# A change to a kernel

A Trainium2 kernel in Tile. Each change is traced through the code before it is run; then its result is given, and at the end why.

## The inputs

From the reference program:

~~~python
D_MODEL = 1024
BATCH = 1
SEQ = 1024
DEPTH = 1
PLE_DIM = 256
ATT_HEADS = 8
ATT_KV_HEADS = 2
HEAD_DIM = 64
ATT_WIDTH = ATT_HEADS * HEAD_DIM
KV_WIDTH = ATT_KV_HEADS * HEAD_DIM
WINDOW = 128
BLOCK_Q = 128
ROPE_THETA = 10000.0
RWKV_HEADS = 8
RWKV_HEAD = 64
RWKV_WIDTH = RWKV_HEADS * RWKV_HEAD
DECAY_LORA = 64
AAA_LORA = 64
GATE_LORA = 128
RWKV_GN_EPS = 64e-5
ATT_COLS = ATT_WIDTH + 2 * KV_WIDTH
SHIFT_COLS = 3 * RWKV_WIDTH + DECAY_LORA + AAA_LORA + GATE_LORA
GATE_COLS = 2 * D_MODEL
IN_WIDTH = ATT_COLS + SHIFT_COLS + GATE_COLS
N_GROUPS = 4
EXPERTS_PER_GROUP = 8
N_EXPERTS = N_GROUPS * EXPERTS_PER_GROUP
TOP_K = 2
D_EXPERT = 512
MOE_BLOCK = 256
NORM_EPS = 1e-6
NEG_INF = -1e30
kernel_name = "hybrid_swa_rwkv7_hiermoe_block"
~~~

The reference program's inputs, by name, type and shape:

~~~text
x: float32 [1, 1024, 1024]
p: float32 [1, 1, 1024, 256]
positions: int32 [1, 1024]
ln_mix: float32 [1, 1024]
w_in: float32 [1, 1024, 4608]
mu_shift: float32 [1, 1792]
w0: float32 [1, 512]
w_decay_up: float32 [1, 64, 512]
a0: float32 [1, 512]
w_aaa_up: float32 [1, 64, 512]
w_gate_up: float32 [1, 128, 512]
k_k: float32 [1, 512]
k_a: float32 [1, 512]
r_k: float32 [1, 512]
ln_x_w: float32 [1, 512]
ln_x_b: float32 [1, 512]
sinks: float32 [1, 8]
w_branch_att: float32 [1, 512, 1024]
w_branch_rwkv: float32 [1, 512, 1024]
w_out: float32 [1, 1024, 1024]
ln_moe: float32 [1, 1024]
w_group: float32 [1, 1024, 4]
b_group: float32 [1, 4]
w_expert: float32 [1, 1024, 32]
b_expert: float32 [1, 32]
w_gate_e: float32 [1, 32, 1024, 512]
w_up_e: float32 [1, 32, 1024, 512]
w_down_e: float32 [1, 32, 512, 1024]
ln_ple: float32 [1, 1024]
w_ple_gate: float32 [1, 1024, 1024]
w_ple_proj: float32 [1, 256, 1024]
ln_final: float32 [1024]
~~~

## The kernel

This version passes the check below. Parts that the changes do not touch are left out, as marked.

~~~python
import math
from contextlib import ExitStack, nullcontext
from itertools import chain
import concourse.bass as bass
import concourse.tile as tile
from concourse import mybir
from concourse._compat import with_exitstack
F32 = mybir.dt.float32
F32R = mybir.dt.float32r
I32 = mybir.dt.int32
U32 = mybir.dt.uint32
AF = mybir.ActivationFunctionType
ALU = mybir.AluOpType
AX = mybir.AxisListType
PSUM = bass.MemoryType.PSUM
DRAM = bass.MemoryType.DRAM
S = 1024
D = 1024
NT = 8
NE = 32
CAP = 88
KEEP = {"1": (29, 36, 36, 999), "0": (50, 999), "x": (0, 999)}
NOV = 24
NEC = 12
ROUTE_LAG = 8
F_FR, F_PR, F_CH, F_INV = 2, 1, 1, 2
DE = 512
M_G, M_U = 4, 4
NS = 2.0 ** 26
NEP = {"ep": 4, "eb": 5}
VEC = {}
# ... lines 32 to 36 left out
NV = _o
CA = {}
# ... lines 39 to 43 left out
NCA = _o
CB = {}
# ... lines 46 to 50 left out
NCB = _o
def _splits(c, bits, n):
    out = []
    for _ in range(n):
        m, e = math.frexp(c)
        q = math.floor(m * (1 << bits))
        p = math.ldexp(q, e - bits)
        out.append(p)
        c -= p
    return out
class Kern:
    def __init__(self, tc, a):
        self.tc, self.nc, self.a = tc, tc.nc, a
    def mm(self, out, l, r, start=True, stop=True, skip=False):
        return self.nc.tensor.matmul(out, l, r, start=start, stop=stop, skip_group_check=skip)
    def tr(self, out, in_):
        k = in_.shape[0]
        return self.nc.tensor.transpose(out, in_, self.ident[:k, :k])
    def ptile(self, tag="w", bufs=None):
        return self.ps.tile([128, 512], F32, name="ps_" + tag, tag="py" if tag == "mm2" else tag, bufs=bufs or self.psb[tag])
    def blk(self, z, name, dt=F32):
        pool, n = self.big[z]
        return pool.tile([128, 4096], dt, name=name, tag="b" + z, bufs=n)
    def split_into(self, hi, lo, raw):
        self.nc.scalar.activation(hi, raw, AF.Copy)
        self.nc.vector.tensor_sub(lo, raw, hi.bitcast(F32))
    def split(self, raw, n, tag, bufs=2, eng=None):
        nc = self.nc
        shp = list(raw.shape)
        wh = self.wp.tile(shp, F32R, name=tag + "h", tag=tag + "h", bufs=bufs)
        wl = self.wp.tile(shp, F32R, name=tag + "l", tag=tag + "l", bufs=bufs)
        nc.scalar.activation(wh, raw, AF.Copy)
        (eng or nc.vector).tensor_tensor(wl, raw, wh.bitcast(F32), op=ALU.subtract)
        return wh, wl
    def stage_a_load(self, xp, ts):
        xs = []
        for t in ts:
            x = xp.tile([128, D], F32, name="x", bufs=8)
            self.nc.sync.dma_start(x, self.a["x"][t * 128:(t + 1) * 128, :])
            xs.append(x)
        return xs
# ... lines 92 to 115 left out
    def gemm_steps(self, p, wh, wl, hh, hl, hf, nk, k0=0, k1=None):
        sl = slice(hf * 512, hf * 512 + 512)
        for k in range(k0, k1 or nk):
            self.mm(p, wh[:, k, :], hh[k][:, sl], start=(k == 0), stop=False)
            self.mm(p, wh[:, k, :], hl[k][:, sl], start=False, stop=False)
            self.mm(p, wl[:, k, :], hh[k][:, sl], start=False, stop=(k == nk - 1))
            yield
    def chunk_gemm(self, wh, wl, hh, hl, hf, nk=8, tag="mm"):
        p = self.ptile(tag)
        for _ in self.gemm_steps(p, wh, wl, hh, hl, hf, nk):
            pass
        return p
    def w_cols(self, w, c0, n=128, nk=8):
        raw = self.wp.tile([128, 8, 128], F32, name="raw", tag="raw", bufs=2)
        v = raw[:, :nk, :n]
        self.nc.sync.dma_start(v, w.rearrange("(k p) n -> p k n", p=128)[:, :, c0:c0 + n])
        return v
    def w_chunks(self, w, c0, c1, nk=8):
        for c in range(c0 // 128, c1 // 128):
            wh, wl = self.split(self.w_cols(w, c * 128, nk=nk), 128, "w")
            yield c, wh, wl
    def stage_b_rwkv(self, hh, hl):
        nc = self.nc
        for c, wh, wl in self.w_chunks(self.a["w_in"], 768, 2560):
# ... lines 140 to 142 left out
            for hf in range(2):
                p = self.chunk_gemm(wh, wl, hh, hl, hf)
                t1 = self.ep.tile([128, 512], F32, name="t1", tag="ep", bufs=NEP["ep"])
# ... lines 146 to 155 left out
    def qkv_out(self, c, hf, p):
        t1 = self.ep.tile([128, 512], F32, name="t1", tag="ep", bufs=NEP["ep"])
        self.nc.scalar.activation(t1, p, AF.Copy)
        self.nc.sync.dma_start(self.qkvd[c, :, hf * 512:hf * 512 + 512], t1)
    def stage_b_qkv(self, hh, hl, c0):
        for c, wh, wl in self.w_chunks(self.a["w_in"], c0 * 128, 768):
            for hf in range(2):
                self.qkv_out(c, hf, self.chunk_gemm(wh, wl, hh, hl, hf))
    def stage_b_gates(self, hh, hl):
# ... lines 165 to 167 left out
        for c in range(20, 36):
# ... lines 169 to 173 left out
            for hf, k0, k1 in order:
# ... lines 175 to 179 left out
                t1 = self.ep.tile([128, 512], F32, name="t1", tag="ep", bufs=NEP["ep"])
# ... lines 181 to 183 left out
    def fill(self, n):
        for _ in range(n):
            next(self.filler, None)
    def rope_tables(self, pool):
        nc = self.nc
        MAGIC = 12582912.0
        n = 256
        pi = pool.tile([128, 8], I32, name="pos_i")
        nc.sync.dma_start(pi, self.a["positions"].rearrange("(t p) -> p t", p=128))
        pf = pool.tile([128, 8], F32, name="pos_f")
        nc.vector.tensor_copy(pf, pi)
        r = pool.tile([128, 8, 32], F32, name="rp_r")
        k = pool.tile([128, 8, 32], F32, name="rp_k")
        kh = pool.tile([128, 8, 32], F32, name="rp_kh")
# ... lines 198 to 217 left out
    def att_block(self, n, ap):
# ... lines 219 to 222 left out
        def rope(p, nh, dst_add):
            v = p.rearrange("p (h s f) -> p h s f", h=nh, s=2)
            ra = ap.tile([128, 8, 2, 32], F32, name="ra", bufs=1)[:, :nh]
            rb = ap.tile([128, 8, 2, 32], F32, name="rb", bufs=1)[:, :nh]
            nc.vector.tensor_tensor(ra, v, cos[:, None, None, :].to_broadcast([128, nh, 2, 32]), op=ALU.mult)
            for s in range(2):
                nc.vector.tensor_tensor(rb[:, :, s, :], v[:, :, 1 - s, :],
                                        cs[:, n, 1 + s, None, :].to_broadcast([128, nh, 32]), op=ALU.mult)
            dst_add(ra, rb)
        qkv = ap.tile([128, 6, 128], F32, name="qkv", bufs=2)
# ... lines 233 to 236 left out
        qr = ap.tile([128, 512], F32, name="qr", bufs=1)
# ... lines 238 to 242 left out
        kr = ap.tile([128, 2, 2, 64], F32, name="kr", bufs=1)
        def kadd(ra, rb):
            f = lambda t: t.rearrange("p h s f -> p h (s f)")[:, :, None, :].to_broadcast([128, 2, 2, 64])
            nc.vector.tensor_add(kr, f(ra), f(rb))
        rope(pk[:, 0:128], 2, kadd)
        V = ap.tile([128, 128], F32, name="V", bufs=3)
# ... lines 249 to 252 left out
        qT = ap.tile([128, 4, 128], F32, name="qT", bufs=2)
# ... lines 254 to 257 left out
        kT = ap.tile([128, 2, 128], F32, name="kT", bufs=3)
# ... lines 259 to 262 left out
        sm = ap.tile([128, 4, 2, 256], F32, name="sm", bufs=1)
        mx = ap.tile([128, 8], F32, name="mx", bufs=2)
# ... lines 265 to 279 left out
        nm = ap.tile([128, 8], F32, name="nm", bufs=2)
        nc.vector.tensor_max(nm, mx, self.sinks)
        se = ap.tile([128, 8], F32, name="se", bufs=2)
# ... lines 283 to 285 left out
        den = ap.tile([128, 8], F32, name="den", bufs=2)
# ... lines 287 to 291 left out
        py = self.ptile("py")
# ... lines 293 to 295 left out
        for j in range(4):
# ... lines 297 to 301 left out
            PT = ap.tile([128, 512], F32, name="PT", bufs=2)
# ... lines 303 to 313 left out
        yT = ap.tile([128, 4, 128], F32, name="yT", bufs=1)
        nc.scalar.activation(yT.rearrange("p a b -> p (a b)"), py, AF.Copy)
        nc.sync.dma_start(self.yaT.rearrange("c p t -> p c t")[:, :, tok], yT)
    def rwkv_front(self, b, rp):
        nc = self.nc
        st = {}
        tok = slice(b * 128, b * 128 + 128)
        zr = rp.tile([128, 14, 128], F32, name="zr", bufs=1)
        nc.sync.dma_start(zr, self.zT.rearrange("c p t -> p c t")[:, :, tok])
        vs = rp.tile([128, 4, 2, 64], F32, name="vs", bufs=1)
# ... lines 324 to 328 left out
        f = lambda n: rp.tile([128, 4, 128], F32, name=n, tag="f", bufs=5)
        flat = lambda t: t.rearrange("p a b -> p (a b)")
        bc = lambda n: self.vec[:, VEC[n]][:, :, None].to_broadcast([128, 4, 128])
        xw = rp.tile([128, 128], F32, name="xw", bufs=1)
# ... lines 333 to 337 left out
        sg = f("sg")
        nc.scalar.activation(flat(sg), p, AF.Tanh, scale=0.5)
        nc.scalar.activation(flat(sg), flat(sg), AF.Identity, bias=self.one)
# ... lines 341 to 348 left out
        ex = rp.tile([128, 4, 2, 65], F32, name="ex", bufs=1)
        ei = rp.tile([128, 4, 2, 64], F32, name="ei", bufs=1)
# ... lines 351 to 354 left out
        el = rp.tile([128, 4, 2, 1], F32, name="el", bufs=3)
# ... lines 356 to 361 left out
        nn = rp.tile([128, 8], F32, name="nn", bufs=2)
# ... lines 363 to 385 left out
        bk = rp.tile([128, 4, 2, 2, 64], F32, name="bk", bufs=1)
        stk = rp.tile([128, 4, 2, 2, 128], F32, name="stk", bufs=2)
# ... lines 388 to 401 left out
        bonus = rp.tile([128, 4, 128], F32, name="bonus", bufs=2)
        nc.vector.tensor_tensor(bonus, p.rearrange("p (a b) -> p a b", a=4), v, op=ALU.mult)
        st["bonus"] = bonus
        xg = rp.tile([128, 128], F32, name="xg", bufs=2)
        nc.scalar.activation(xg, zr[:, 13, :], AF.Tanh, scale=0.5)
        nc.vector.tensor_scalar(xg, xg, 0.5, 0.5, op0=ALU.mult, op1=ALU.add)
        st["xg"] = xg
        return st
    def rwkv_pairs(self, b, st, rp):
        nc = self.nc
        bk, stk = st["bk"], st["stk"]
        ab = rp.tile([128, 2, 4, 128], F32, name="ab", bufs=2)
# ... lines 414 to 430 left out
        x = rp.tile([128, 2, 4, 64], F32, name="xd", tag="f", bufs=5)
        nc.vector.tensor_tensor(x, ab[:, :, :, 0:64], self.ca[:, CA["dm"]][:, None, None, :].to_broadcast([128, 2, 4, 64]),
                                op=ALU.mult)
        xc = rp.tile([128, 8, 16], F32, name="xc", bufs=1)
        nc.vector.tensor_reduce(xc, x.rearrange("p c j (q t) -> p (c j) t q", q=4), op=ALU.add, axis=AX.X)
        nc.sync.dma_start(dA.rearrange("cj p t -> p cj t"), xc)
        sa = rp.tile([64, 16, 16], F32, name="sa", bufs=1)
        nc.sync.dma_start(sa, dA.rearrange("cj (q s) t -> (cj q) s t", q=8))
        T = rp.tile([64, 2, 16, 16], F32, name="T16", bufs=1)
        tmp = rp.tile([64, 128], F32, name="sub", bufs=1)
# ... lines 441 to 450 left out
        dc = rp.tile([128, 16, 16], F32, name="dc", bufs=1)
        nc.sync.dma_start(dc, dT.rearrange("z cj p t -> p (z cj) t"))
        st["dc"] = dc
    def rwkv_tokmajor(self, b, st, rp):
# ... lines 455 to 457 left out
        for c in range(2):
# ... lines 459 to 461 left out
            t = rp.tile([128, 4, 128], F32, name="bkt", bufs=3)
# ... lines 463 to 465 left out
        svu = [rp.tile([128, 4, 2, 64], F32, name="svu", bufs=4) for _ in range(2)]
# ... lines 467 to 474 left out
    def rwkv_inverse(self, b, st, rp):
# ... lines 476 to 481 left out
        n = lambda name: rp.tile(shp, F32, name=name, tag="td", bufs=4)
# ... lines 483 to 494 left out
        for i in range(3):
# ... lines 496 to 499 left out
            x = n("x") if i < 2 else rp.tile(shp, F32, name="tt", bufs=2)
# ... lines 501 to 503 left out
    def rwkv_chunk(self, b, c, st, nxt, rp):
# ... lines 505 to 507 left out
            st["py"] = [self.ptile("py") for _ in range(2)]
# ... lines 509 to 523 left out
        zs = rp.tile([128, 4, 64], F32, name="zs", bufs=2)
# ... lines 525 to 532 left out
        if not last:
# ... lines 534 to 539 left out
            fc = rp.tile([128, 4, 1], F32, name="fc", bufs=2)
            nc.gpsimd.tensor_tensor(fc, el[:, :, c], eln, op=ALU.mult)
            tmp = rp.tile([128, 4, 64], F32, name="tmp", bufs=2)
# ... lines 543 to 550 left out
    def rwkv_out(self, b, st, rp):
        nc = self.nc
        fy = [p[:, :256].rearrange("p (a v) -> p a v", a=4) for p in st["py"]]
        g = lambda n: rp.tile([128, 4, 128], F32, name=n, tag="g", bufs=2)
        st8 = rp.tile([128, 8], F32, name="st8", bufs=2)
# ... lines 556 to 564 left out
        vr = rp.tile([128, 8], F32, name="vr", bufs=2)
# ... lines 566 to 585 left out
        st = sts[b]
# ... lines 587 to 598 left out
    def rwkv_first(self, sts, rp):
        st = sts[0] = self.rwkv_front(0, rp)
        self.rwkv_pairs(0, st, rp)
        self.rwkv_tokmajor(0, st, rp)
        self.rwkv_inverse(0, st, rp)
    def mixer_consts(self, cp):
        nc, a = self.nc, self.a
        self.ca = cp.tile([128, NCA], F32, name="ca")
        self.ident = cp.tile([128, 128], F32, name="ident")
        nc.sync.dma_start(self.ident, a["ca"][:, CA["ident"]])
        self.omu = cp.tile([128, 14], F32, name="omu")
        self.zlast = cp.tile([128, 14], F32, name="zlast")
        self.ha0 = cp.tile([128, 4], F32, name="ha0")
        self.nka = cp.tile([128, 4], F32, name="nka")
        self.omka = cp.tile([128, 4], F32, name="omka")
        self.wdw0 = cp.tile([128, 512], F32, name="wdw0")
        self.wa = cp.tile([128, 512], F32, name="wa")
        self.wg = cp.tile([128, 512], F32, name="wg")
        self.rkb = cp.tile([128, 4, 128], F32, name="rkb")
        self.sinks = cp.tile([128, 8], F32, name="sinks")
        self.sm = cp.tile([128, 4, 64], F32, name="s_master")
        self.one = cp.tile([128, 1], F32, name="one")
        nc.vector.memset(self.one, 1.0)
        self.mhalf = cp.tile([128, 1], F32, name="mhalf")
# ... lines 623 to 638 left out
    def common(self, ctx):
        nc, tc = self.nc, self.tc
        gp = ctx.enter_context(tc.tile_pool(name="glob", bufs=1))
        self.gp = gp
        self.vec = gp.tile([128, NV], F32, name="vec")
        nc.sync.dma_start(self.vec, self.a["vec"])
        self.eps6 = gp.tile([128, 1], F32, name="eps6")
        nc.vector.memset(self.eps6, 1e-6)
        self.epsg = gp.tile([128, 1], F32, name="epsg")
        nc.vector.memset(self.epsg, 64e-5)
        dp = ctx.enter_context(tc.tile_pool(name="dram", bufs=1, space=DRAM))
        self.zT = dp.tile([14, 128, S], F32, name="zT")
        self.qkvd = dp.tile([6, 128, S], F32, name="qkvd")
        self.dA = [dp.tile([8, 128, 16], F32, name=f"dA{i}") for i in range(2)]
        self.dT = [dp.tile([2, 8, 128, 16], F32, name=f"dT{i}") for i in range(2)]
        self.gT = dp.tile([16, 128, S], F32, name="gT")
        self.yaT = dp.tile([4, 128, S], F32, name="yaT")
        self.yrT = dp.tile([4, 128, S], F32, name="yrT")
        self.mA = dp.tile([8, 128, S], F32, name="mA")
        self.x2d = dp.tile([S, D], F32, name="x2d")
        self.h2d = dp.tile([S, D], F32, name="h2d")
        self.yb = dp.tile([2 * S, D], F32, name="yb")
        self.ovt = dp.tile([NOV * CAP, 4], F32, name="ovt")
        self.ps = ctx.enter_context(tc.tile_pool(name="ps", bufs=1, space=PSUM))
        self.psb = {"mm": 2, "w": 2, "c": 2, "py": 2, "mm2": 2}
    def mixer(self):
        tc, nc = self.tc, self.nc
        R = dict(side="right")
        self.c_w = ExitStack()
        self.wp = self.c_w.enter_context(tc.tile_pool(name="wp", bufs=1, **R))
        self.ep = self.c_w.enter_context(tc.tile_pool(name="ep", bufs=1, **R))
        c_m = ExitStack()
        self.mixer_consts(c_m.enter_context(tc.tile_pool(name="mc", bufs=1, **R)))
        hb = [self.blk("0", f"h{i}", F32R) for i in range(4)]
        hh, hl = ([hb[k // 4 * 2 + i][:, (k % 4) * S:(k % 4 + 1) * S] for k in range(8)] for i in range(2))
        with tc.tile_pool(name="xp", bufs=1) as xp:
# ... lines 675 to 684 left out
        with tc.tile_pool(name="qk", bufs=1) as ap:
            self.stage_b_qkv(hh, hl, 2)
            self.cos_sin = ap.tile([128, 8, 3, 32], F32, name="cos_sin")
# ... lines 688 to 692 left out
        with tc.tile_pool(name="rp", bufs=1) as rp:
# ... lines 694 to 700 left out
    def lazy(f):
        yield from f()
    def load_y(self, z, src, name, pool):
        hi, lo = self.blk(z, name + "h", F32R), self.blk(z, name + "l", F32R)
        y = tuple([t[:, c * S:c * S + S] for c in range(4)] for t in (hi, lo))
        for h in range(2):
            for c in range(4):
                sl = slice(c * S + h * 512, c * S + h * 512 + 512)
                t = pool.tile([128, 512], F32, name="ysp", tag="ep", bufs=NEP[pool.name])
                self.nc.sync.dma_start(t, src[c, :, h * 512:h * 512 + 512])
                self.split_into(hi[:, sl], lo[:, sl], t)
            yield y
    def branch_w(self, name, c2):
        raw = self.wp.tile([128, 4, 256], F32, name="raw", tag="raw", bufs=2)
        self.nc.sync.dma_start(raw, self.a[name].rearrange("(k p) n -> p k n", p=128)[:, :, c2 * 256:c2 * 256 + 256])
        return self.split(raw, 256, "w")
    def branch(self, name, y, br, emit, tags, pool, w=None):
# ... lines 718 to 720 left out
        for c2 in range(4):
            (wh, wl), w = w, self.branch_w(name, c2 + 1) if c2 < 3 else None
            for i in range(2):
                c = 2 * c2 + i
                cs = slice(i * 128, i * 128 + 128)
                for h in range(2):
                    g = pool.tile([128, 512], F32, name="g", tag="ep", bufs=NEP[pool.name])
# ... lines 728 to 732 left out
    def branch_a(self):
        for y in self.load_y("0", self.yaT, "ya", self.ep):
            pass
        def emit(c, h, g, p):
            self.nc.vector.tensor_tensor(g, g, p, op=ALU.mult)
            self.nc.sync.dma_start(self.mA[c, :, h * 512:h * 512 + 512], g)
        yield from self.branch("w_branch_att", y, 0, emit, ("mm",), self.ep)
    def branch_b(self, eb):
        ly = self.load_y("1", self.yrT, "yb", eb)
        next(ly)
        for _ in self.filler:
# ... lines 744 to 748 left out
        def emit(c, h, g, p):
            ma = self.ep.tile([128, 512], F32, name="ma", tag="ep", bufs=NEP["ep"])
            nc.sync.dma_start(ma, self.mA[c, :, h * 512:h * 512 + 512])
            nc.vector.tensor_tensor(g, g, p, op=ALU.mult)
            nc.vector.tensor_add(g, g, ma)
            for q in range(2):
                sl = slice(c * 256, c * 256 + 256)
                self.split_into(self.mhi[2 * h + q][:, sl], self.mlo[2 * h + q][:, sl], g[:, q * 256:q * 256 + 256])
        for _ in self.branch("w_branch_rwkv", y, 1, emit, ("mm", "c"), eb):
            pass
    def load_wo(self):
        v = self.a["w_out"].rearrange("(k p) n -> p k n", p=128)
        w = []
        for n, z in enumerate("02"):
            lo, hi = self.blk(z, f"wol{n}", F32R), self.blk(z, f"woh{n}", F32R)
            for k in range(0, 8, 2):
                sl = slice(k * 512, k * 512 + 1024)
                raw = self.wp.tile([128, 2, 512], F32, name="raw", tag="raw", bufs=2)
                self.nc.sync.dma_start(raw, v[:, k:k + 2, n * 512:n * 512 + 512])
                self.split_into(hi[:, sl], lo[:, sl], raw.rearrange("p k n -> p (k n)"))
            w.append([[t[:, k * 512:k * 512 + 512] for k in range(8)] for t in (hi, lo)])
        return w
    def mean_sq(self, pool, x, tag):
        jk = pool.tile([128, D], F32, name="jk", tag="jk", bufs=1)
        m = pool.tile([128, 1], F32, name=tag + "m", tag=tag + "m", bufs=4)
        self.nc.scalar.activation(jk, x, AF.Square, accum_out=m)
        return m
    def rsqrt1(self, pool, m, tag, f=1.0):
        V = self.nc.vector
        r = pool.tile([128, 1], F32, name=tag + "r", tag=tag + "r", bufs=2)
        s = pool.tile([128, 1], F32, name=tag + "s", tag=tag + "s", bufs=2)
# ... lines 780 to 788 left out
    def rsqrt(self, pool, m, tag, bufs=2):
        nc = self.nc
        shp = list(m.shape)
        r = pool.tile(shp, F32, name=tag + "r", tag=tag + "r", bufs=bufs)
        s = pool.tile(shp, F32, name=tag + "s", tag=tag + "s", bufs=bufs)
# ... lines 794 to 796 left out
        for _ in range(3):
# ... lines 798 to 801 left out
    def w_out(self, pool, w, rt):
        nc, a = self.nc, self.a
        tags = ("mm", "c")
        self.logits = self.ptile("py")
        sq = [pool.tile([128, 2], F32, name=f"x2q{i}") for i in range(NT)]
        xs = [[None, None] for _ in range(NT)]
        side = []
        def run():
            for g in list(side):
                if next(g, None) is None:
                    side.remove(g)
        for s in range(2 * NT):
            n, i = s // NT, s % NT
            (wh, wl), tok, sl = w[n], slice(i * 128, i * 128 + 128), slice(n * 512, n * 512 + 512)
            x = xs[i][n] = pool.tile([128, 512], F32, name="x2", bufs=10)
            nc.sync.dma_start(x, a["x"][tok, sl])
            mh, ml = self.mhi[i // 2], self.mlo[i // 2]
            p = self.ptile(tags[s % 2])
            for k in range(8):
                ms = slice(k * 256 + (i % 2) * 128, k * 256 + (i % 2) * 128 + 128)
                self.mm(p, mh[:, ms], wh[k], start=(k == 0), stop=False)
                self.mm(p, mh[:, ms], wl[k], start=False, stop=False)
                self.mm(p, ml[:, ms], wh[k], start=False, stop=(k == 7))
                run()
            nc.vector.tensor_tensor(x, x, p, op=ALU.add)
            jk = pool.tile([128, 512], F32, name="jk", tag="h2", bufs=3)
            nc.scalar.activation(jk, x, AF.Square, accum_out=sq[i][:, n:n + 1])
            nc.sync.dma_start(self.x2d[tok, sl], x)
            if n == 0:
                nc.gpsimd.tensor_scalar(sq[i][:, 0:1], sq[i][:, 0:1], NS / D, NS * 1e-6, op0=ALU.mult, op1=ALU.add)
            r = self.route_norm(pool, i, xs[i], sq[i]) if n else None
            side.append(self.route_logits(pool, rt, i, x, r, n))
        while side:
            run()
    def route_consts(self, pool, keep):
        nc, a = self.nc, self.a
        self.cb = pool.tile([128, NCB], F32, name="cb")
        nc.sync.dma_start(self.cb, a["cb"])
        self.lnm = pool.tile([128, D], F32, name="lnm")
        nc.sync.dma_start(self.lnm, a["ln_moe"][None, :].to_broadcast([128, D]))
        self.wr = pool.tile([128, 8, 36], F32, name="wr")
# ... lines 843 to 846 left out
        self.br = pool.tile([128, 36], F32, name="br")
        nc.sync.dma_start(self.br[:, 0:4], a["b_group"][None, :].to_broadcast([128, 4]))
        nc.sync.dma_start(self.br[:, 4:36], a["b_expert"][None, :].to_broadcast([128, 32]))
        self.M = keep.tile([128, NT, 2, 32], F32, name="M")
        self.pk = keep.tile([128, NT, 2], F32, name="pk")
        self.C = pool.tile([128, NT + 1, 32], F32, name="C")
        nc.vector.memset(self.C[:, 0], 0.0)
        self.val = keep.tile([128, NT, 2, 4], F32, name="val")
# ... lines 855 to 859 left out
        self.jrow = keep.tile([128, NOV], F32, name="jrow")
        nc.vector.tensor_copy(self.jrow, self.cb[:, CB["jrow"]])
        self.slots = self.ptile("py")
    def route_norm(self, pool, i, xs, sq):
        nc, V = self.nc, self.nc.vector
        m = pool.tile([128, 1], F32, name="rmm", bufs=2)
        V.scalar_tensor_tensor(m, sq[:, 1:2], NS / D, sq[:, 0:1], op0=ALU.mult, op1=ALU.add)
        r = self.rsqrt1(pool, m, "rm", None)
        for n in range(2):
            sl = slice(n * 512, n * 512 + 512)
            h = pool.tile([128, 512], F32, name="h2", tag="h2", bufs=3)
            nc.scalar.activation(h, xs[n], AF.Copy, scale=r)
            nc.gpsimd.tensor_tensor(h, h, self.lnm[:, sl], op=ALU.mult)
            nc.sync.dma_start(self.h2d[i * 128:i * 128 + 128, sl], h)
        return r
    def route_logits(self, pool, rt, i, x, r, q):
# ... lines 876 to 880 left out
        hT = pool.tile([128, 4, 128], F32, name="h2T", bufs=2)
# ... lines 882 to 891 left out
    def route_tile(self, rt, i, r, pl):
        nc, V, cb = self.nc, self.nc.vector, self.cb
        cnt = [0]
        def t(*shape):
            cnt[0] += 1
            return rt.tile([128] + list(shape), F32, name=f"ro{cnt[0]}", bufs=2)
        L = t(36)
        V.scalar_tensor_tensor(L, pl, r, self.br, op0=ALU.mult, op1=ALU.add)
        def first_max(oh, src, n):
            mx, v, vm = t(1), t(n), t(1)
            V.tensor_reduce(mx, src, op=ALU.max, axis=AX.X)
            V.scalar_tensor_tensor(v, src, mx, cb[:, CB[f"desc{n}"]], op0=ALU.is_equal, op1=ALU.mult)
            V.tensor_reduce(vm, v, op=ALU.max, axis=AX.X)
            V.tensor_scalar(oh, v, vm, None, op0=ALU.is_equal)
            return mx
        G, EL = L[:, 0:4], L[:, 4:36].rearrange("p (g e) -> p g e", g=4)
# ... lines 908 to 918 left out
        M = self.M[:, i]
# ... lines 920 to 923 left out
        for _ in range(ROUTE_LAG):
# ... lines 925 to 946 left out
        for k in range(2):
            so = rt.tile([128, CAP], F32, name="so", bufs=3)
# ... lines 949 to 951 left out
    def route(self, pool, keep):
        nc, V, cb = self.nc, self.nc.vector, self.cb
        cnt = [0]
        def t(*shape):
            cnt[0] += 1
            return pool.tile([128] + list(shape), F32, name=f"rf{cnt[0]}")
        BIG = 1e6
        tt, tmp = t(96)[:CAP], t(64)[:CAP]
        self.gidx0 = keep.tile([128, 3], I32, name="gidx0")[:CAP]
        V.tensor_scalar(self.gidx0, self.slots[:CAP, 32:35], -1.0, 0.0, op0=ALU.add, op1=ALU.max)
        V.tensor_copy(tt, self.slots[:CAP, :96])
        idx = keep.tile([128, 64], I32, name="idx")[:CAP]
        V.tensor_scalar(tmp, tt[:, 0:64], 0.0, BIG, op0=ALU.is_equal, op1=ALU.mult)
        V.scalar_tensor_tensor(idx, tt[:, 0:64], -1.0, tmp, op0=ALU.add, op1=ALU.add)
        self.sidx, self.gidx = idx[:, 0:32], idx[:, 32:64]
        self.sw = keep.tile([128, 32], F32, name="sw")[:CAP]
        V.tensor_copy(self.sw, tt[:, 64:96])
        pc = self.ptile()[:, 0:32]
        self.mm(pc, cb[:, CB["ones"]], self.C[:, NT])
# ... lines 971 to 974 left out
        self.nb = keep.tile([128, 32], F32, name="nb")
        V.tensor_reduce(self.nb, cmp, op=ALU.add, axis=AX.X)
        V.tensor_reduce(n, self.nb, op=ALU.add, axis=AX.X)
        self.nover = keep.tile([128, 1], I32, name="nover")
        V.tensor_copy(self.nover, n)
    def overflow_tables(self, mo, ov):
        V = self.nc.vector
        self.ej = ov.tile([128, NOV], I32, name="ej")
        self.ovi = ov.tile([128, 2 * NT], I32, name="ovi")
        nt = [0, None]
        def t(*shape):
            n = math.prod(shape)
            if nt[1] is None or nt[0] + n > D:
                nt[:] = 0, mo.tile([128, D], F32, name="ovt", tag="y", bufs=3)
            v = nt[1][:, nt[0]:nt[0] + n]
            nt[0] += n
            return v.rearrange("p (a b) -> p a b", a=shape[0]) if len(shape) == 2 else v
        BIG = 1e6
        nb, cur = self.nb, t(32)
        V.tensor_copy(cur, nb)
        for sft in (1, 2, 4, 8, 16):
            nx = t(32)
            V.tensor_copy(nx[:, :sft], cur[:, :sft])
            V.tensor_add(nx[:, sft:], cur[:, sft:], cur[:, :32 - sft])
            cur = nx
        ost, og, under, ej = t(32), t(2 * NT), t(2 * NT), t(NOV)
        V.tensor_sub(ost, cur, nb)
        pk, mp = self.pk.rearrange("p t k -> p (t k)"), t(2 * NT, 32)
        V.tensor_tensor(mp, self.M.rearrange("p t k e -> p (t k) e"), ost[:, None, :].to_broadcast([128, 2 * NT, 32]), op=ALU.mult)
        V.tensor_reduce(og, mp, op=ALU.add, axis=AX.X)
        V.scalar_tensor_tensor(og, og, float(CAP), pk, op0=ALU.mult, op1=ALU.add)
        V.tensor_scalar(under, pk, float(CAP), BIG, op0=ALU.is_lt, op1=ALU.mult)
        V.scalar_tensor_tensor(self.ovi, og, -float(CAP), under, op0=ALU.add, op1=ALU.add)
        je = t(NOV, 32)
        V.tensor_tensor(je, self.jrow[:, :, None].to_broadcast([128, NOV, 32]),
                        cur[:, None, :].to_broadcast([128, NOV, 32]), op=ALU.is_ge)
        V.tensor_reduce(ej, je, op=ALU.add, axis=AX.X)
        V.tensor_scalar(ej, ej, 31.0, None, op0=ALU.min)
        V.tensor_copy(self.ej, ej)
    def xt(self, mo, n):
        return mo.tile([128, 1024], F32R, name=n, tag=n, bufs=2)
    def gather(self, xg, gidx):
        self.nc.gpsimd.indirect_dma_start(out=xg, out_offset=None, in_=self.h2d[:, :],
                                          in_offset=bass.IndirectOffsetOnAxis(ap=gidx, axis=0),
                                          bounds_check=S - 1, oob_is_err=False)
    def expert_rows(self, mo, xg):
        nc = self.nc
        xh = self.xt(mo, "xh")[:, :8 * CAP].rearrange("p (k t) -> p k t", k=8)
        xl = self.xt(mo, "xl")[:, :8 * CAP].rearrange("p (k t) -> p k t", k=8)
        for q in range(2):
            p = self.ptile("c")
            for k in range(4):
                c = (4 * q + k) * 128
                self.tr(p[:, k * CAP:(k + 1) * CAP], xg[:, c:c + 128])
            f = lambda t: t[:, 4 * q:4 * q + 4, :].rearrange("p a b -> p (a b)")
            p = p[:, :4 * CAP]
            nc.scalar.activation(f(xh), p, AF.Copy)
            nc.vector.tensor_sub(f(xl), p, f(xh).bitcast(F32))
        return xh, xl
    def expert_raw(self, w, z):
        n = w.shape[1]
        raw = self.blk(z, "mraw").rearrange("p (k n) -> p k n", n=n)
        v = w.rearrange("(k p) n -> p k n", p=128)
        h = v.shape[1] // 2
        for q in range(2):
            self.rawdma = self.nc.sync.dma_start(raw[:, q * h:q * h + h, :], v[:, q * h:q * h + h, :])
        return [raw]
    def pieces(self, mo, raw, n):
        nc = self.nc
        st = 1024 // n
        src = (r[:, k0:k0 + st, :] for r in raw for k0 in range(0, r.shape[1], st))
        for k0, r in enumerate(src):
            wh = mo.tile([128, st, n], F32R, name="wh", tag="mwh", bufs=3)
            wl = mo.tile([128, st, n], F32R, name="wl", tag="mwl", bufs=3)
            nc.scalar.activation(wh, r, AF.Copy)
            nc.vector.tensor_sub(wl, r, wh.bitcast(F32))
            for i in range(st):
                yield k0 * st + i, wh[:, i, :], wl[:, i, :]
    def expert_in(self, mo, x, w, mid=None, at=4):
        xh, xl = x
        p = self.ptile("mm")[:CAP]
        for k, wh, wl in self.pieces(mo, w, DE):
            if k == at and mid:
                mid()
            self.mm(p, xh[:, k, :], wh, start=(k == 0), stop=False)
            self.mm(p, xh[:, k, :], wl, start=False, stop=False)
            self.mm(p, xl[:, k, :], wh, start=False, stop=(k == 7))
        return p
    def expert_gate(self, mo, x, w, mid=None):
        p = self.expert_in(mo, x, w, mid, M_G)
        sg = mo.tile([CAP, DE], F32, name="sg", bufs=2)
        self.nc.scalar.activation(sg, p, AF.Silu)
        return sg
    def expert_up(self, mo, x, w, sg, mid=None):
        p = self.expert_in(mo, x, w, mid, M_U)
        self.nc.vector.tensor_tensor(sg, sg, p, op=ALU.mult)
    def expert_hidden(self, mo, sg):
        nc = self.nc
        p = self.ptile("w")
        for k in range(4):
            self.tr(p[:, k * CAP:(k + 1) * CAP], sg[:, k * 128:(k + 1) * 128])
        p = p[:, :4 * CAP]
        hh = mo.tile([128, 4, CAP], F32R, name="hh", bufs=2)
        hl = mo.tile([128, 4, CAP], F32R, name="hl", bufs=2)
        fl = lambda t: t.rearrange("p a b -> p (a b)")
        nc.scalar.activation(fl(hh), p, AF.Copy)
        nc.vector.tensor_sub(fl(hl), p, fl(hh).bitcast(F32))
        return hh, hl
    def expert_down(self, mo, h, w, sidx, sw):
        nc = self.nc
        hh, hl = h
        pd = [self.ptile("py")[:CAP] for _ in range(2)]
        for k, wh, wl in self.pieces(mo, w, D):
            for n in range(2):
                sl = slice(n * 512, n * 512 + 512)
                self.mm(pd[n], hh[:, k, :], wh[:, sl], start=(k == 0), stop=False)
                self.mm(pd[n], hh[:, k, :], wl[:, sl], start=False, stop=False)
                self.mm(pd[n], hl[:, k, :], wh[:, sl], start=False, stop=(k == 3))
        y = mo.tile([128, D], F32, name="y", tag="y", bufs=3)[:CAP]
        nc.scalar.activation(y[:, 0:512], pd[0], AF.Copy, scale=sw)
        nc.vector.tensor_scalar(y[:, 512:1024], pd[1], sw, None, op0=ALU.mult)
        nc.gpsimd.indirect_dma_start(out=self.yb[:, :], out_offset=bass.IndirectOffsetOnAxis(ap=sidx, axis=0),
                                     in_=y, in_offset=None, bounds_check=2 * S - 1, oob_is_err=False)
    def overflow(self, mo, ov):
        nc, tc, a = self.nc, self.tc, self.a
        val = self.val.rearrange("p t k q -> p (t k) q")
        nov = nc.values_load(self.nover[0:1, 0:1], min_val=0, max_val=NOV - 1)
        with tc.If(nov > 0):
            self.overflow_tables(mo, ov)
            xg = mo.tile([128, D], F32, name="ovxg", tag="y", bufs=3)[:CAP]
            nc.vector.memset(xg, 0.0)
            init = mo.tile([CAP, NOV, 4], F32, name="ovinit", tag="y", bufs=3)
            nc.vector.memset(init, 1e6)
            nc.sync.dma_start(self.ovt.rearrange("(j p) q -> p j q", p=CAP), init)
            for i in range(2 * NT):
                nc.gpsimd.indirect_dma_start(
                    out=self.ovt[:, :], out_offset=bass.IndirectOffsetOnAxis(ap=self.ovi[:, i:i + 1], axis=0),
                    in_=val[:, i, :], in_offset=None, bounds_check=NOV * CAP - 1, oob_is_err=False)
            with tc.For_i(0, nov) as j:
                tab = ov.tile([CAP, 4], F32, name="ovtab")
                nc.sync.dma_start(tab, self.ovt[bass.ds(j * CAP, CAP), :])
                ti = ov.tile([CAP, 4], I32, name="ovti")
                nc.vector.tensor_scalar(ti, tab, -1.0, None, op0=ALU.add)
                ev = nc.sync.value_load(self.ej[0:1, bass.ds(j, 1)], min_val=0, max_val=NE - 1)
                def raw(n):
                    w = a[n][bass.ds(ev, 1)].rearrange("a k n -> (a k) n")
                    v = w.rearrange("(k p) n -> p k n", p=128)
                    st = 1024 // v.shape[2]
                    for k in range(0, v.shape[1], st):
                        t = mo.tile([128, 1024], F32, name="ovraw", tag="y", bufs=3).rearrange("p (k n) -> p k n", k=st)
                        nc.sync.dma_start(t, v[:, k:k + st, :])
                        yield t
                self.gather(xg, ti[:, 1:2])
                x = self.expert_rows(mo, xg)
                sg = self.expert_gate(mo, x, raw("w_gate_e"))
                self.expert_up(mo, x, raw("w_up_e"), sg)
                self.expert_down(mo, self.expert_hidden(mo, sg), raw("w_down_e"), ti[:, 0:1], tab[:, 2:3])
    def moe(self, mo, keep):
        nc, tc, a = self.nc, self.tc, self.a
        wg, wu, wd = (a[n] for n in ("w_gate_e", "w_up_e", "w_down_e"))
        order = [wg[0]]
        for e in range(NE):
            order += [wu[e]] + ([wg[e + 1]] if e + 1 < NE else []) + [wd[e]]
        raws = [(self.expert_raw(w, z), z) for w, z in zip(order[:3] + order[4:9], "1110000x")]
        n, free = [9, 0], {"0": 0, "1": 0, "x": 0}
        def raw():
            r, z = raws.pop(0)
            n[1] += 1
            if not z:
                pass
            elif n[1] > KEEP[z][free[z]]:
                free[z] += 1
            elif n[0] < len(order):
                raws.append((self.expert_raw(order[n[0]], z), z))
                n[0] += 1
            return r
        ple = self.ple_in()
        last = [0]
        def step(e):
            if free["1"] > 0 and (last[0] < 1 or e >= last[0] + 3) and (free["1"] > 2 or last[0] == 0):
                if last[0] == 0:
                    last[0] = e
                next(ple, None)
        xgs = [t[:CAP] for t in self.xgs]
        def gath(e):
            if e < NE:
                self.gather(xgs[e % 3], (self.gidx0 if e < 3 else self.gidx)[:, e:e + 1])
        for e in range(2):
            gath(e)
        with tc.tile_pool(name="ov", bufs=1) as ov:
            self.overflow(mo, ov)
        late = [mo.tile([128, D], F32, name="lraw", tag="y", bufs=3) for _ in range(3)] + self.xgs[2:]
        for k, t in enumerate(late):
            nc.sync.dma_start(t, order[3][k * 128:k * 128 + 128, :])
        raws.insert(3, ([t.rearrange("p (k n) -> p k n", k=1) for t in late], None))
        nx = {}
        def rows(e):
            nx["x"] = self.expert_rows(mo, xgs[e % 3])
            gath(e + 3)
        def hidden(e, sg):
            nx["h"] = self.expert_hidden(mo, sg)
        rows(0)
        x = nx["x"]
        sg = self.expert_gate(mo, x, raw())
        for e in range(NE):
            more = e + 1 < NE
            self.expert_up(mo, x, raw(), sg, (lambda: rows(e + 1)) if more else None)
            step(e)
            if more:
                x = nx["x"]
                nsg = self.expert_gate(mo, x, raw(), lambda: hidden(e, sg))
            else:
                hidden(e, sg)
            self.expert_down(mo, nx["h"], raw(), self.sidx[:, e:e + 1], self.sw[:, e:e + 1])
            sg = nsg
            if e == 0:
                gath(2)
            if e % 3 == 0:
                step(e)
        for _ in ple:
# ... lines 1195 to 1197 left out
        raw = self.blk("1", "ppr")
# ... lines 1199 to 1226 left out
    def ple_proj(self, i, n):
        th, tl, wh, wl = self.ple
        p = self.ptile("c")
        for k in range(2):
            t = slice(k * S + i * 128, k * S + i * 128 + 128)
            w = slice(k * D + n * 512, k * D + n * 512 + 512)
            self.mm(p, th[:, t], wh[:, w], start=(k == 0), stop=False)
            self.mm(p, th[:, t], wl[:, w], start=False, stop=False)
            self.mm(p, tl[:, t], wh[:, w], start=False, stop=(k == 1))
        self.nc.scalar.activation(self.pps[i][:, n * 512:n * 512 + 512], p, AF.Copy, scale=0.5)
    def tail_x(self, pool, mo, i):
        nc = self.nc
        tok = slice(i * 128, i * 128 + 128)
        m = pool.tile([128, 2], F32, name="rpm2", bufs=3)
        x = self.xgs[i % 6 - 3] if i % 6 >= 3 else mo.tile([128, D], F32, name="x3", tag="mwh", bufs=3)
        with self.tc.issue_after(self.yin.ins) if i else nullcontext():
            nc.sync.dma_start(x, self.x2d[tok, :])
        for q in range(2):
            sl = slice(q * 512, q * 512 + 512)
            y = mo.tile([128, 2, 512], F32, name="yin", tag="mwl", bufs=3)
            self.yin = nc.sync.dma_start(y, self.yb.rearrange("(t k) d -> t k d", k=2)[tok, :, sl])
            for k in range(2):
                nc.vector.tensor_add(x[:, sl], x[:, sl], y[:, k])
            nc.scalar.activation(y[:, 0], x[:, sl], AF.Square, accum_out=m[:, q:q + 1])
        return x, m
    def tail_front(self, pool, mo, x, m):
# ... lines 1253 to 1262 left out
        ms = pool.tile([128, 1], F32, name="rpm", bufs=2)
        nc.vector.tensor_add(ms, m[:, 0:1], m[:, 1:2])
        return x, th, tl, self.rsqrt1(pool, ms, "rp", 4.0)
    def tail_back(self, pool, mo, i, lnf, xt, pp, out):
# ... lines 1267 to 1270 left out
        m = pool.tile([128, 3], F32, name="rfm2", bufs=2)
# ... lines 1272 to 1274 left out
        for n, (c0, w, tag) in enumerate(parts):
            sl = slice(c0, c0 + w)
            p = self.ptile(tag)[:, :w]
            for j, (k, wh, wl) in enumerate(self.pg):
                ks = slice(k * 128, k * 128 + 128)
                self.mm(p, th[:, ks], wh[:, sl], start=(j == 0), stop=False)
                self.mm(p, th[:, ks], wl[:, sl], start=False, stop=False)
                self.mm(p, tl[:, ks], wh[:, sl], start=False, stop=(j == 7))
            sg = mo.tile([128, 512], F32, name="psg", tag="sg", bufs=2)[:, :w]
            nc.scalar.activation(sg, p, AF.Tanh, scale=r)
            nc.vector.scalar_tensor_tensor(sg, sg, 1.0, pp[:, sl], op0=ALU.add, op1=ALU.mult)
            nc.vector.tensor_add(x[:, sl], x[:, sl], sg)
            nc.scalar.activation(sg, x[:, sl], AF.Square, accum_out=m[:, n:n + 1])
            if last:
                (nc.gpsimd if n == 2 else nc.vector).tensor_tensor(x[:, sl], x[:, sl], lnf[:, sl], op=ALU.mult)
            if n == 1:
                ms = pool.tile([128, 1], F32, name="rfm", bufs=2)
# ... lines 1292 to 1294 left out
        if last:
            nc.vector.scalar_tensor_tensor(ms, m[:, 2:3], NS / D, ms, op0=ALU.mult, op1=ALU.add)
        r = self.rsqrt1(pool, ms, "rf", None if last else 1.0)
        if last:
            nc.scalar.activation(x[:, :512], x[:, :512], AF.Copy, scale=r)
            nc.vector.tensor_scalar(x[:, 512:], x[:, 512:], r, None, op0=ALU.mult)
            for sl in (slice(0, 512), slice(512, D)):
                nc.sync.dma_start(out[tok, sl], x[:, sl])
        else:
            nc.vector.scalar_tensor_tensor(x, x, r, lnf, op0=ALU.mult, op1=ALU.mult)
            nc.sync.dma_start(out[tok, :], x)
    def load_pg(self, mo):
        nc = self.nc
        v = self.a["w_ple_gate"].rearrange("(k p) n -> p k n", p=128)
        self.pg = []
        st = self.blk("x", "pgr")
        raws = [st[:, n * D:n * D + D] for n in range(4)] + self.xgs + [mo.tile([128, D], F32, name="pgr7", tag="y", bufs=3)]
        prev = self.rawdma
        for k0, k1 in ((0, 6), (6, 8)):
            with self.tc.issue_after(prev.ins):
                for k in range(k0, k1):
                    nc.sync.dma_start(raws[k], v[:, k, :])
            for k in range(k0, k1):
                if k % 4 == 0:
                    hi, lo = (self.blk("10"[k // 4], f"pg{c}{k}", F32R) for c in "hl")
                sl = slice(k % 4 * D, k % 4 * D + D)
                g = self.vec[:, VEC["ln_ple"]][:, k:k + 1]
                nc.scalar.activation(hi[:, sl], raws[k], AF.Copy, scale=g)
                nc.vector.scalar_tensor_tensor(lo[:, sl], raws[k], g, hi[:, sl].bitcast(F32),
                                               op0=ALU.mult, op1=ALU.subtract)
                self.pg.append((k, hi[:, sl], lo[:, sl]))
            prev = yield
    def tail(self, pool, mo, out):
# ... lines 1328 to 1330 left out
        lnf = mo.tile([128, D], F32, name="lnf", tag="y", bufs=3)
        xs = {0: self.tail_x(pool, mo, 0)}
        pg.send(self.yin)
        nc.sync.dma_start(lnf, a["ln_final"][None, :].to_broadcast([128, D]))
        fr = {0: self.tail_front(pool, mo, *xs.pop(0))}
        xs[1] = self.tail_x(pool, mo, 1)
        for i in range(NT):
            if i + 2 < NT:
                xs[i + 2] = self.tail_x(pool, mo, i + 2)
            if i + 1 < NT:
                fr[i + 1] = self.tail_front(pool, mo, *xs.pop(i + 1))
            self.tail_back(pool, mo, i, lnf, fr.pop(i), self.pps[i], out)
    def run(self, out):
        tc = self.tc
        with ExitStack() as ctx:
            self.common(ctx)
            self.big = {"0": (ctx.enter_context(tc.tile_pool(name="big0", bufs=1, side="right")), 4)}
            self.mixer()
            self.post_mixer(out)
    def post_mixer(self, out):
        tc, nc = self.tc, self.nc
        with ExitStack() as ctx:
            keep = ctx.enter_context(tc.tile_pool(name="keep", bufs=1))
            self.big["1"] = (ctx.enter_context(tc.tile_pool(name="big1", bufs=1)), 3)
            with tc.tile_pool(name="big2", bufs=1) as b2:
                self.big["2"] = (b2, 3)
                with tc.tile_pool(name="eb", bufs=1) as eb:
# ... lines 1358 to 1361 left out
                rt = c_rt.enter_context(tc.tile_pool(name="rt", bufs=1, side="right"))
                self.route_consts(rt, keep)
                self.ident = keep.tile([128, 128], F32, name="identk")
                nc.vector.tensor_copy(self.ident, self.cb[:, CB["ident"]])
                with tc.tile_pool(name="op", bufs=1, side="right") as op:
                    self.w_out(op, w, rt)
            self.big["x"] = ctx.enter_context(tc.tile_pool(name="bigx", bufs=1)), 1
            xp = ctx.enter_context(tc.tile_pool(name="xgp", bufs=1))
            self.xgs = [xp.tile([128, D], F32, name=f"xg{i}") for i in range(3)]
            with tc.tile_pool(name="ro", bufs=1, side="right") as ro:
                self.route(ro, keep)
            c_rt.close()
            mo = ctx.enter_context(tc.tile_pool(name="mo", bufs=1, side="right"))
            self.moe(mo, keep)
            with tc.tile_pool(name="tail", bufs=1) as tp:
                self.tail(tp, mo, out)
def host_consts():
# ... lines 1379 to 1392 left out
    same = (p[:, None] // 64) == (p[None] // 64)
# ... lines 1394 to 1407 left out
    cb[:, CB["ecap"]] = float(CAP) * (1 + np.arange(NEC))[None]
    cb[:, CB["jrow"]] = np.arange(NOV)[None]
    return ca, cb
def host_arrays(inputs):
# ... lines 1412 to 1429 left out
INS = ["x", "p", "positions", "vec", "ca", "cb", "w_in", "w0", "w_decay_up", "w_aaa_up", "w_gate_up", "sinks",
       "w_branch_att", "w_branch_rwkv", "w_out", "ln_moe", "w_group", "b_group", "w_expert", "b_expert",
       "w_gate_e", "w_up_e", "w_down_e", "w_ple_gate", "w_ple_proj", "ln_final"]
def hybrid_layer_kernel(tc, a, out):
    Kern(tc, a).run(out)
def kernel(**inputs):
# ... lines 1436 to 1441 left out
    aps = {n: nc.dram_tensor(f"in_{n}_dram", h[n].shape, mybir.dt.from_np(h[n].dtype), kind="ExternalInput").ap()
           for n in INS}
    out = nc.dram_tensor("out_0_dram", (1, S, D), F32, kind="ExternalOutput").ap()
# ... lines 1445 to 1449 left out
~~~

## The check

Each version is built for the chip and then run in the instruction-level simulator with its race detector on. The run must end, and the outputs must be finite and agree with the reference within bounds. A version can fail by a data race, a semaphore race, a deadlock, NaN or inf, wrong values, a read of memory that it has not written, or a refusal by the build. The simulator fills memory that was never written with NaN and refuses most reads of bytes that still belong to an earlier tile. Tile gives a tile its slot at its first write; tiles of one tag take their slots in the order in which the code first writes them, while other ready work may be reordered; a deadlock over slots is found when the kernel is built. The race detector takes semaphore waits and drains, with what follows from them, as order. Queue order serves between TensorE's matmuls and transposes, except in the row-tile case below; on another engine it does not order a compute instruction's write after an earlier compute instruction's read, whatever the distance. It also counts as data races, when nothing orders them, two engines on one PSUM bank and 32-partition quadrant, reads included; two matmuls from different row tiles of one tiling mode into one bank and quadrant; and two Pool instructions in which different Q7 cores both read or both write the same 16 partitions, the cores being counted from each operand's start partition. A wait on an engine's compute instruction covers its earlier compute instructions. Most reads of SBUF or PSUM bytes last written under another tensor's name are refused, padding included.

## Change 1, to the kernel above

~~~diff
--- before.py
+++ after.py
@@ -985,7 +985,7 @@
         def t(*shape):
             n = math.prod(shape)
             if nt[1] is None or nt[0] + n > D:
-                nt[:] = 0, mo.tile([128, D], F32, name="ovt", tag="y", bufs=3)
+                nt[:] = 0, mo.tile([128, D], F32, name="ovt", tag="mwl", bufs=3)
             v = nt[1][:, nt[0]:nt[0] + n]
             nt[0] += n
             return v.rearrange("p (a b) -> p a b", a=shape[0]) if len(shape) == 2 else v
@@ -1080,7 +1080,7 @@
         nc.scalar.activation(fl(hh), p, AF.Copy)
         nc.vector.tensor_sub(fl(hl), p, fl(hh).bitcast(F32))
         return hh, hl
-    def expert_down(self, mo, h, w, sidx, sw):
+    def expert_down(self, mo, h, w, sidx, sw, y=None):
         nc = self.nc
         hh, hl = h
         pd = [self.ptile("py")[:CAP] for _ in range(2)]
@@ -1090,7 +1090,7 @@
                 self.mm(pd[n], hh[:, k, :], wh[:, sl], start=(k == 0), stop=False)
                 self.mm(pd[n], hh[:, k, :], wl[:, sl], start=False, stop=False)
                 self.mm(pd[n], hl[:, k, :], wh[:, sl], start=False, stop=(k == 3))
-        y = mo.tile([128, D], F32, name="y", tag="y", bufs=3)[:CAP]
+        y = (self.yp.tile([128, D], F32, name="y", tag="y", bufs=3) if y is None else y)[:CAP]
         nc.scalar.activation(y[:, 0:512], pd[0], AF.Copy, scale=sw)
         nc.vector.tensor_scalar(y[:, 512:1024], pd[1], sw, None, op0=ALU.mult)
         nc.gpsimd.indirect_dma_start(out=self.yb[:, :], out_offset=bass.IndirectOffsetOnAxis(ap=sidx, axis=0),
@@ -1101,9 +1101,9 @@
         nov = nc.values_load(self.nover[0:1, 0:1], min_val=0, max_val=NOV - 1)
         with tc.If(nov > 0):
             self.overflow_tables(mo, ov)
-            xg = mo.tile([128, D], F32, name="ovxg", tag="y", bufs=3)[:CAP]
+            xg = mo.tile([128, D], F32, name="ovxg", tag="xl", bufs=2)[:CAP]
             nc.vector.memset(xg, 0.0)
-            init = mo.tile([CAP, NOV, 4], F32, name="ovinit", tag="y", bufs=3)
+            init = mo.tile([CAP, NOV, 4], F32, name="ovinit", tag="mwh", bufs=3)
             nc.vector.memset(init, 1e6)
             nc.sync.dma_start(self.ovt.rearrange("(j p) q -> p j q", p=CAP), init)
             for i in range(2 * NT):
@@ -1121,14 +1121,15 @@
                     v = w.rearrange("(k p) n -> p k n", p=128)
                     st = 1024 // v.shape[2]
                     for k in range(0, v.shape[1], st):
-                        t = mo.tile([128, 1024], F32, name="ovraw", tag="y", bufs=3).rearrange("p (k n) -> p k n", k=st)
+                        t = mo.tile([128, 1024], F32, name="ovraw", tag="mwl", bufs=3).rearrange("p (k n) -> p k n", k=st)
                         nc.sync.dma_start(t, v[:, k:k + st, :])
                         yield t
                 self.gather(xg, ti[:, 1:2])
                 x = self.expert_rows(mo, xg)
                 sg = self.expert_gate(mo, x, raw("w_gate_e"))
                 self.expert_up(mo, x, raw("w_up_e"), sg)
-                self.expert_down(mo, self.expert_hidden(mo, sg), raw("w_down_e"), ti[:, 0:1], tab[:, 2:3])
+                self.expert_down(mo, self.expert_hidden(mo, sg), raw("w_down_e"), ti[:, 0:1], tab[:, 2:3],
+                                 mo.tile([128, D], F32, name="ovy", tag="xh", bufs=2))
     def moe(self, mo, keep):
         nc, tc, a = self.nc, self.tc, self.a
         wg, wu, wd = (a[n] for n in ("w_gate_e", "w_up_e", "w_down_e"))
@@ -1159,13 +1160,16 @@
         def gath(e):
             if e < NE:
                 self.gather(xgs[e % 3], (self.gidx0 if e < 3 else self.gidx)[:, e:e + 1])
+        late = [self.yp.tile([128, D], F32, name="lraw", tag="y", bufs=3) for _ in range(3)] + self.xgs[2:]
+        def late_load(k):
+            nc.sync.dma_start(late[k], order[3][k * 128:k * 128 + 128, :])
+        for k in range(3):
+            late_load(k)
         for e in range(2):
             gath(e)
         with tc.tile_pool(name="ov", bufs=1) as ov:
             self.overflow(mo, ov)
-        late = [mo.tile([128, D], F32, name="lraw", tag="y", bufs=3) for _ in range(3)] + self.xgs[2:]
-        for k, t in enumerate(late):
-            nc.sync.dma_start(t, order[3][k * 128:k * 128 + 128, :])
+        late_load(3)
         raws.insert(3, ([t.rearrange("p (k n) -> p k n", k=1) for t in late], None))
         nx = {}
         def rows(e):
@@ -1308,7 +1312,7 @@
         v = self.a["w_ple_gate"].rearrange("(k p) n -> p k n", p=128)
         self.pg = []
         st = self.blk("x", "pgr")
-        raws = [st[:, n * D:n * D + D] for n in range(4)] + self.xgs + [mo.tile([128, D], F32, name="pgr7", tag="y", bufs=3)]
+        raws = [st[:, n * D:n * D + D] for n in range(4)] + self.xgs + [self.yp.tile([128, D], F32, name="pgr7", tag="y", bufs=3)]
         prev = self.rawdma
         for k0, k1 in ((0, 6), (6, 8)):
             with self.tc.issue_after(prev.ins):
@@ -1328,7 +1332,7 @@
         nc, a = self.nc, self.a
         pg = self.load_pg(mo)
         next(pg)
-        lnf = mo.tile([128, D], F32, name="lnf", tag="y", bufs=3)
+        lnf = self.yp.tile([128, D], F32, name="lnf", tag="y", bufs=3)
         xs = {0: self.tail_x(pool, mo, 0)}
         pg.send(self.yin)
         nc.sync.dma_start(lnf, a["ln_final"][None, :].to_broadcast([128, D]))
@@ -1366,6 +1370,7 @@
                 with tc.tile_pool(name="op", bufs=1, side="right") as op:
                     self.w_out(op, w, rt)
             self.big["x"] = ctx.enter_context(tc.tile_pool(name="bigx", bufs=1)), 1
+            self.yp = ctx.enter_context(tc.tile_pool(name="yp", bufs=1))
             xp = ctx.enter_context(tc.tile_pool(name="xgp", bufs=1))
             self.xgs = [xp.tile([128, D], F32, name=f"xg{i}") for i in range(3)]
             with tc.tile_pool(name="ro", bufs=1, side="right") as ro:
~~~

### Trace

1. The hunks, in order.
- `overflow_tables`: the `ovt` scratch tiles move from tag `y` to tag `mwl` of `mo` (3 slots).
- `expert_down`: takes an optional `y`; the default now comes from `self.yp`, tag `y`.
- `overflow`: `ovxg` moves to tag `xl` (2 slots), `ovinit` to tag `mwh` (3 slots).
- `raw`: `ovraw` moves to tag `mwl`; the loop's output tile `ovy` takes tag `xh` (2 slots).
- `moe`: three `lraw` tiles come from `self.yp` and are loaded before `overflow`; `late_load(3)` into `xgs[2]` stays after it.
- `load_pg`: `pgr7` from `self.yp`.
- `tail`: `lnf` from `self.yp`.
- `post_mixer`: pool `yp` opens on the left side, between `bigx` and `xgp`.

2. Does `yp` fit? Tag `y` is 3 × 4096 B = 12 KiB per partition. It leaves `mo` and enters `yp`, so during `moe` and `tail` the total is unchanged. The new overlap is with `rt` and `ro`, since `yp` opens before `self.route(ro, keep)` and `c_rt.close()`. At that point the large pools are `big0` 64 KiB, `big1` 48, `bigx` 16, `xgp` 12 and `yp` 12, together 152 KiB. During `w_out`, `big0`, `big1` and `big2` alone held 160 KiB beside `rt`, `keep` and `op`. The new point is 8 KiB lower in large pools and lacks `op` (`x2` alone is 20 KiB); `ro` holds small tiles. `NCB` and part of `route` are left out, so no full sum can be formed, but the comparison gives room.

3. Do retagged tiles fit their slots? `xl`, `xh`: `[128, 1024]` of 4 bytes, 4096 B. `mwh`, `mwl`: `st * n` = 1024 elements, 4096 B. `ovxg`, `ovraw`, `ovt`, `ovy` are 4096 B; `ovinit` is 24 × 4 × 4 = 384 B. The `bufs` values agree with the tags: 2 for `xl`/`xh`, 3 for `mwh`/`mwl`. `tail_x` already puts F32 tiles under `mwh` and `mwl`, so mixed dtypes in a tag are present in the printed code. No slot grows.

4. `ovt` under `mwl`: are more than three alive? Counts: `cur` 32, five `nx` 160, `ost` 32, `og` 16, `under` 16, `ej` 24, total 280 in tile A. `mp` = 16 × 32 = 512 brings A to 792. `je` = 24 × 32 = 768 would bring A to 1560, which exceeds 1024, so tile B opens. Two tiles in three slots; all readers are Vector instructions within `overflow_tables`, finished before the loop needs them. This closes.

5. `ovinit` under `mwh`: written by `memset`, read once by the DMA to `self.ovt`, then released before `For_i`. No `wh` is written earlier in `mo`. Its release waits for nothing in the loop.

6. `ovxg` under `xl`: `xg` is written by `memset` before the loop and rewritten by `self.gather(xg, ...)` on each trip, so it holds slot 0 throughout. `expert_rows` takes `xl` in slot 1, read last by `self.mm(p, xl[:, k, :], wh, ...)` in `expert_up`. Exactly two tiles for two slots. Each trip's `xl` ends inside the body, so slot 1 is free for the next trip. After the `If`, `rows(0)` needs a slot and both are released. Tight, but sufficient.

7. `ovy` under `xh`: `xh` takes one slot at `nc.scalar.activation(f(xh), p, AF.Copy)`, and `ovy` takes the other at `y[:, 0:512]`. Both halves of rows `:CAP` are written before the scatter reads `y`. Two tiles, two slots; closed.

8. `ovraw` and `wl` share `mwl`. `pieces` pulls `r` from the generator first, so the code order of first writes is raw0 (DMA), wl0 (`tensor_sub(wl, r, wh.bitcast(F32))`), raw1, wl1, and so on. For gate, `st` = 1024 // 512 = 2, four raws. In `pieces`, `r.shape[1]` = 2 = `st`, one piece per raw. Can the raw prefetch take all three slots and starve `wl`? Tiles of one tag are first written in code order, so raw1 cannot take a slot before wl0 has.
- raw0 takes slot a, wl0 slot b, raw1 slot c.
- wl1 needs a slot: raw0 is released once the activation into wh0 and the `tensor_sub` into wl0 have read it; neither depends on wl1. wl1 takes a.
- raw2 needs b (wl0, released after its matmuls for k = 0, 1, which need only wh0, wl0, `xh`, `xl`) or c (raw1, released after wl1). Either comes free.
- wl3, the last of gate, needs a slot while raw3 is held: raw2 and wl2 are both releasable without it.
Up repeats this with four pairs. Down has `st` = 1, `v.shape[1]` = 4, four pairs, with six matmuls per `wl`. At most two tiles must be alive at once, raw_k and wl_k, against three slots. On the Sync queue a raw load that waits for a slot holds back only later loads, and the releases it needs come from Scalar, Vector and TensorE work fed by earlier loads. No cycle forms.

9. `wh` under `mwh` in the loop has all three slots after `ovinit` ends; unchanged otherwise.

10. The early `lraw` loads. They fill all three `y` slots from before the `If` until `expert_down` of expert 0 consumes them. Does anything inside the `If` ask for tag `y`? `ovt`, `ovxg`, `ovinit`, `ovraw` are retagged, and `y is None` is false for the loop's call, so the conditional expression never creates a `self.yp` tile there. The loads read the input `order[3]` = `wd[0]` (order: `wg[0]`, `wu[0]`, `wg[1]`, `wd[0]`), rows 0 to 383, and write fresh tiles. `late_load(3)` loads rows 384 to 511 into `xgs[2]`; `gath(0)` and `gath(1)` touch only `xgs[0]` and `xgs[1]`. The order relative to `rows(0)` and `gath(2)` is the old one.

11. First `y` in the main loop: written after the k = 3 matmuls, by which time `pieces` has read `lraw` 0 to 2, so their slots are released. Later experts rotate through three slots, each released by its scatter. `pgr7` and `lnf` take two slots in the tail, in the same code order as before.

12. Left out: `ple_in`, `tail_front`, part of `tail_back`, part of `tail`. Whether they use tag `y` of `mo` is not printed. If one did, `mo` would keep up to 12 KiB beside `yp`; the verdict does not rest on that.

13. Do the `yp` bytes overlap a closed pool? `yp` lands where `big2` lay. Every `yp` tile is fully written before its read: `lraw` by a 128 × 1024 DMA, `y` on rows `:CAP` and read on those rows, `pgr7` and `lnf` by DMA. No read precedes a write. Pool order stays nested: `yp` and `xgp` close through `ctx` in reverse, and `ov` opens and closes above them.

14. Weighing. No printed line gives a stale read, a wrong index or an illegal operand. The riskiest new access is the shared `mwl` tag inside `For_i`; it is closed by `for k0, r in enumerate(src)` followed by `nc.vector.tensor_sub(wl, r, wh.bitcast(F32))`, which alternate raw and `wl` in first-write order with two live tiles in three slots. Next is tag `xl`, full with `ovxg` and `xl` but not over. A slot deadlock at build ranks first among the remaining possibilities, a space refusal through unseen lines second; neither follows from the steps. The forecast is a pass.

Verdict before the run: it passes the check (chance of passing: 72 in 100).

### Result

The version passed the check.

## Why change 1 passed

A near version deadlocked:

~~~text
DeadlockException: Deadlock detected!
Tile y_9844 (needed by I-9561, BassTileConditionalBlock from kernel.py::1102) is waiting for a slot of tag 'y' (without tag= or offset=, a tile's tag is its name) of pool 'yp' (bufs=3); all of that tag's slots are held by lraw_9532, lraw_9533, lraw_9534.
Tile mraw_9871 (needed by I-9872, InstDMACopy from kernel.py::1040) is waiting for a slot of tag 'b1' of pool 'big1' (bufs=3); all of that tag's slots are held by mraw_9508, mraw_9511, mraw_9514.
Tile mraw_10087 (needed by I-10088, InstDMACopy from kernel.py::1040) is waiting for a slot of tag 'b0' of pool 'big0' (bufs=4); all of that tag's slots are held by mraw_9517, mraw_9520, mraw_9523, mraw_9526.
[cut]
~~~

From that version to this one:

~~~diff
--- before.py
+++ after.py
@@ -1081,5 +1081,5 @@
         nc.vector.tensor_sub(fl(hl), p, fl(hh).bitcast(F32))
         return hh, hl
-    def expert_down(self, mo, h, w, sidx, sw):
+    def expert_down(self, mo, h, w, sidx, sw, y=None):
         nc = self.nc
         hh, hl = h
@@ -1091,5 +1091,5 @@
                 self.mm(pd[n], hh[:, k, :], wl[:, sl], start=False, stop=False)
                 self.mm(pd[n], hl[:, k, :], wh[:, sl], start=False, stop=(k == 3))
-        y = self.yp.tile([128, D], F32, name="y", tag="y", bufs=3)[:CAP]
+        y = (self.yp.tile([128, D], F32, name="y", tag="y", bufs=3) if y is None else y)[:CAP]
         nc.scalar.activation(y[:, 0:512], pd[0], AF.Copy, scale=sw)
         nc.vector.tensor_scalar(y[:, 512:1024], pd[1], sw, None, op0=ALU.mult)
@@ -1129,5 +1129,6 @@
                 sg = self.expert_gate(mo, x, raw("w_gate_e"))
                 self.expert_up(mo, x, raw("w_up_e"), sg)
-                self.expert_down(mo, self.expert_hidden(mo, sg), raw("w_down_e"), ti[:, 0:1], tab[:, 2:3])
+                self.expert_down(mo, self.expert_hidden(mo, sg), raw("w_down_e"), ti[:, 0:1], tab[:, 2:3],
+                                 mo.tile([128, D], F32, name="ovy", tag="xh", bufs=2))
     def moe(self, mo, keep):
         nc, tc, a = self.nc, self.tc, self.a
~~~

The tightest place is tag `y` of `yp`. The three `lraw` tiles are loaded before `tc.If(nov > 0)` and fill its 3 slots. `lraw` is read by `pieces` in expert 0's `expert_down`, which is traced after the `If`. The rule comes from the message and the code: a tile first written inside the conditional block needs a slot that is free, or that can be freed without instructions that have to follow the block.

The near version's `expert_down` always took `self.yp.tile(..., tag="y", bufs=3)`. The message shows `y_9844`, needed by the conditional block I-9561, waiting on slots held by `lraw_9532`, `lraw_9533` and `lraw_9534`. The `mraw` waits on `b1` and `b0` are likely consequences, since their holders are read by experts after the `If`. This deadlock is found at build, so no program results.

Here the loop passes `mo.tile([128, D], F32, name="ovy", tag="xh", bufs=2)`, and `if y is None else y` skips the `yp` tile. Tag `xh` then carries `xh` and `ovy`, two tiles for two slots. In the original kernel the `y` line, then under tag `y` of `mo`, was safe because the `lraw` loads came after `self.overflow(mo, ov)`.

Nothing printed shows whether `nov > 0` on the test inputs. A chip run: not run.

The trace in hindsight. The forecast was right. Step 10 decided it: it saw all three `y` slots held across the `If` and closed the doubt on `y is None` being false for the loop's call. Step 14 ranked the shared `mwl` tag as riskiest, whereas the near run shows the break at tag `y`.

Step 8 has one false count: "six matmuls per `wl`". Six matmuls run per piece in `expert_down`, and two of them read `wl`; the conclusion stands.

Steps 2 and 12 rested on left-out lines, and step 13's "`yp` lands where `big2` lay" guessed at placement. The build settles space and the slot counts for `mwl`, `xl` and `xh`.

To carry over. When a load is moved ahead of a `tc.If` and its tiles are read only after the block, count the slots of their tag that remain, and check every tile written inside the block under that tag, including those made in shared helpers such as `expert_down`.
